# A change to a kernel

A Trainium2 kernel in raw Bass. Each change is traced through the code before it is run; then its result is given, and at the end why.

## The inputs

From the reference program:

~~~python
D_MODEL = 2048
BATCH = 1
SEQ = 512
DEPTH = 1
DEC_BATCH = 8
DEC_SEQ = 8
PAST_LEN = 4096
PAGE_SIZE = 128
D_MIX = D_MODEL
D_CONV = D_MIX // 2
CONV_W = 3
ML_HEADS = 4
ML_DV = (D_MIX // 2) // ML_HEADS
ML_DK = ML_DV // 2
ML_CHUNK = 64
D_FF = ((8 * D_MODEL + 3 * 256 - 1) // (3 * 256)) * 256
EPS = 1e-6
_SPLITS = (D_CONV, D_CONV, D_CONV,
           ML_HEADS * ML_DK, ML_HEADS * ML_DK, ML_HEADS * ML_DV, ML_HEADS * ML_DV,
           ML_HEADS, ML_HEADS)
N_IN = sum(_SPLITS)
_SPLIT_IDX = [sum(_SPLITS[: i + 1]) for i in range(len(_SPLITS) - 1)]
kernel_name = "hybrid_shortconv_mlstm_step"
_drawn_inputs = setup_inputs
def setup_inputs(seed: int = 0) -> dict:
    key = jax.random.key(seed)
    ks = jax.random.split(key, 24)
    nrm = jax.random.normal
    f32 = jnp.float32
    return {
        "x_prompt": nrm(ks[0], (BATCH, SEQ, D_MODEL), f32),
        "x_sample": nrm(ks[1], (DEC_BATCH, DEC_SEQ, D_MODEL), f32),
        "state_conv": nrm(ks[2], (DEPTH, DEC_BATCH, CONV_W - 1, D_CONV), f32),
        "state_mlstm_C": 0.3 * nrm(ks[3], (DEPTH, DEC_BATCH, ML_HEADS, ML_DK, ML_DV), f32),
        "state_mlstm_n": 0.5 * nrm(ks[4], (DEPTH, DEC_BATCH, ML_HEADS, ML_DK), f32),
        "state_mlstm_m": 0.5 * nrm(ks[5], (DEPTH, DEC_BATCH, ML_HEADS), f32),
        "norm1_g": 1.0 + 0.02 * nrm(ks[6], (DEPTH, D_MODEL), f32),
        "w_in": nrm(ks[7], (DEPTH, D_MODEL, N_IN), f32) * D_MODEL ** -0.5,
        "b_igate": -2.0 + 0.1 * nrm(ks[8], (DEPTH, ML_HEADS), f32),
        "b_fgate": jnp.linspace(3.0, 6.0, ML_HEADS, dtype=f32)[None] + 0.1 * nrm(ks[9], (DEPTH, ML_HEADS), f32),
        "conv_w": nrm(ks[10], (DEPTH, CONV_W, D_CONV), f32) * CONV_W ** -0.5,
        "conv_out_g": 1.0 + 0.02 * nrm(ks[11], (DEPTH, D_CONV), f32),
        "mlstm_out_g": 1.0 + 0.02 * nrm(ks[12], (DEPTH, ML_HEADS * ML_DV), f32),
        "w_out": nrm(ks[13], (DEPTH, D_MIX, D_MODEL), f32) * D_MIX ** -0.5,
        "norm2_g": 1.0 + 0.02 * nrm(ks[14], (DEPTH, D_MODEL), f32),
        "w_ffn_gate": nrm(ks[15], (DEPTH, D_MODEL, D_FF), f32) * D_MODEL ** -0.5,
        "w_ffn_up": nrm(ks[16], (DEPTH, D_MODEL, D_FF), f32) * D_MODEL ** -0.5,
        "w_ffn_down": nrm(ks[17], (DEPTH, D_FF, D_MODEL), f32) * D_FF ** -0.5,
        "final_norm_g": 1.0 + 0.02 * nrm(ks[18], (D_MODEL,), f32),
    }
def setup_inputs(seed=0):
    import zlib
    import numpy as np
    out = dict(_drawn_inputs(seed))
    spreads = {}
    factors = {'conv_out_g': 4.746, 'mlstm_out_g': 8.0, 'norm2_g': 4.59, 'final_norm_g': 2.839}
    for name, (base, spread) in spreads.items():
        noise = np.random.default_rng([zlib.crc32(name.encode()), seed]).standard_normal(out[name].shape)
        drawn = base * np.exp(spread * noise) if base else spread * noise
        out[name] = __import__('jax').numpy.asarray(drawn.astype(out[name].dtype))
    for name, factor in factors.items():
        out[name] = (out[name] * factor).astype(out[name].dtype)
    return out
~~~

## The kernel

This version passes the check below. Parts that the changes do not touch are left out, as marked.

~~~python
from contextlib import ExitStack
import concourse.bass as bass
from concourse import mybir
P = 128
ALU = mybir.AluOpType
ACT = mybir.ActivationFunctionType
F32 = mybir.dt.float32
F32R = mybir.dt.float32r
EPS = 1e-6
XTW = 96
BLK_A, BLK_B = 4, 6
ds = bass.ds
class Chain:
    def __init__(self, eng, sem):
        self.eng, self.sem, self.n, self.terms = eng, sem, 0, []
# ... lines 16 to 20 left out
    def link(self, ins):
        ins.then_inc(self.sem, 1)
        self.n += 1
        self.eng.wait_ge(self.sem, self.value())
# ... lines 25 to 27 left out
    def leave(self, start, times, what):
        _, per = self.terms.pop()
        assert self.n - start == per, f"{what}: {self.n - start} links in a round"
        self.n = start + per * times
def hybrid_trunk_step(nc, x_prompt, x_sample, state_conv, state_C, state_n, state_m, norm1_g, w_in,
# ... lines 33 to 35 left out
    TP, D = x_prompt.shape[1], x_prompt.shape[2]
    NB, TS = x_sample.shape[0], x_sample.shape[1]
    T = TP + NB * TS
    HT = T // 2
    KT = D // P
    H, DK, DV = state_C.shape[2:]
    CW, DC = conv_w.shape[1:]
    NG = DC // P
# ... lines 44 to 46 left out
    CH = P
    NC = TP // CH
    SW = T - TP
    XT = T // XTW
    assert T % (2 * XTW) == 0 and DK == P and DV == 2 * P and GH == 2
    assert DC == KT * P // 2 and H * DV == DC and SW == 64 and NC * CH == TP and CW == 3
# ... lines 53 to 59 left out
    V_G1 = V_N + NB * H
    assert V_G1 + KT <= P
    TILES_H = 6 + 3 * GH
    I_OUT = 1 + H * TILES_H
    I_FFN = I_OUT + KT
# ... lines 65 to 76 stand in the diff
    GM = FT // GU
    DK4, DN = 4, 512
    NBD = D // DN
    KC = 2 * DK4
    FS = 2 * KT
    NCH, PPC = FS // KT, KT // 2
# ... lines 83 to 85 left out
    assert FT == GU * GM + 2 and FT - FS == NCD * KC + DK4 and NCD == 1
    BANK_A = (2, 3, 0)
    DOWN_BANK = (2, 3, 1, 4, 0, 5, 6, 7)
    with ExitStack() as ctx:
        sem = lambda name: ctx.enter_context(nc.semaphore(name))
# ... lines 91 to 114 left out
        ss_col = keep("ss_col", [P, XT])
        rstd_col = keep("rstd_col", [P, XT])
        X0 = used[0]
        xhi = keep("xhi", [P, 2 * KT, HT], F32R)
        xlo = keep("xlo", [P, 2 * KT, HT], F32R)
# ... lines 120 to 126 left out
        def region(start):
            pos = [R0 + start]
            def take(name, shape, dt=F32):
                t = at(name, shape, dt, pos[0])
                pos[0] += nbytes(shape)
                assert base + pos[0] <= nc.sbuf_usable_end, (name, base + pos[0])
                return t
            take.pos = pos
            return take
        take = region(0)
        xtok = take("xtok", [XTW, XT, D])
        vrows = take("vrows", [V_G1, P])
        g1_rows = take("g1_rows", [KT, P])
        srows = take("srows", [2 * NB, DC])
# ... lines 141 to 147 stand in the diff
        gate = take("gate", [XTW, XT, 2 * H])
        col = {n: take("col_" + n, [XTW, XT, H]) for n in ("ax", "e", "u", "d", "z", "ln", "rec", "lf")}
        take = region(0)
        row = {n: take("row_" + n, [H, T]) for n in ("li", "lf", "mask", "b", "m", "pre", "l")}
        mprev = take("mprev", [H, NC + NB])
        rows = take("rows", [P, T])
        assert take.pos[0] <= R0 + XB
        take = region(0)
# ... lines 156 to 158 left out
        take = region(XB)
# ... lines 160 to 176 left out
        assert base + R0 + 2 * XB <= nc.sbuf_usable_end
# ... lines 178 to 193 left out
        take = region(cg_at)
# ... lines 195 to 207 left out
        ophi = [at(f"ophi{j}", [P, GK, HT], F32R, a) for j, (a, _) in enumerate(op_at)]
        oplo = [at(f"oplo{j}", [P, GK, HT], F32R, b) for j, (_, b) in enumerate(op_at)]
        opraw = [at(f"opraw{j}", [P, GK, HT], F32, b) for j, (_, b) in enumerate(op_at)]
# ... lines 211 to 226 left out
        cacc = [at(f"cacc{j}", [P, 2, 2, HT], F32, a) for j, a in enumerate((W0 + 10 * OPB, TOP + 11648))]
        assert W0 + 10 * OPB + 4608 <= TOP
        x1t = [at("x1t0", [P, 5, P], F32, TOP + 32384), at("x1t1", [P, 5, P], F32, 2048)]
        HU_AT = (W0, W0 + 18432, W0 + 53248, W0 + 71680)
        hhi = [at(f"hhi{j}", [P, DK4, TP], F32R, a) for j, a in enumerate(HU_AT)]
        hlo = [at(f"hlo{j}", [P, DK4, TP], F32R, a + 8192) for j, a in enumerate(HU_AT)]
        hraw = [at(f"hraw{j}", [P, DK4, TP], F32, a + 8192) for j, a in enumerate(HU_AT)]
        hs = [at(f"hs{j}", [P, DK4, 2, SW], F32R, a + 16384) for j, a in enumerate(HU_AT)]
        hsraw = [at(f"hsraw{j}", [P, DK4, 2, SW], F32, a + 16384) for j, a in enumerate(HU_AT)]
        DW_AT = (X0 + 45056, W0 + 36864, X0, W0 + 71680)
        dwhi = [at(f"dwhi{j}", [P, DK4, DN], F32R, a) for j, a in enumerate(DW_AT)]
        dwlo = [at(f"dwlo{j}", [P, DK4, DN], F32R, a + 8192) for j, a in enumerate(DW_AT)]
        draw = [at(f"draw{j}", [P, DK4, DN], F32, a) for j, a in enumerate((X0 + 28672, X0 + 36864, X0 + 16384))]
# ... lines 240 to 247 left out
        x1_t = nc.dram_tensor("x1_t", [KT, P, T], F32, kind="Internal").ap()
        opr = nc.dram_tensor("opr", [5, P, GK, HT], F32, kind="Internal").ap()
        h_t = nc.dram_tensor("h_t", [FT - FS, P, T], F32, kind="Internal").ap()
        hop = nc.dram_tensor("hop", [7, P, FS // 2, HT], F32, kind="Internal").ap()
        cpart = nc.dram_tensor("cpart", [KT, P, T], F32, kind="Internal").ap()
        x1_tok = nc.dram_tensor("x1_tok", [T, D], F32, kind="Internal").ap()
        ps = ctx.enter_context(nc.psum_tensor("ps", [P, 8, 512], F32))
        ps_flat = ps.rearrange("p a b -> p (a b)")
        pair = lambda i: ps[:, 2 * (i % 2):2 * (i % 2) + 2, 0:HT]
        side = lambda bank, n=T: ps_flat[:, bank * 512:bank * 512 + n]
        side_halves = lambda bank: ps[:, bank:bank + 2, 0:HT]
        conv_pair = lambda i: side_halves(BLK_A + 2 * (i % 2))
        raw_in = [sem("raw_in0"), sem("raw_in1")]
        gained = sem("gained")
        halves_free = sem("halves_free")
# ... lines 263 to 274 stand in the diff
                             "m_ok", "pre_ok", "l_ok", "rows_hi_ok", "rows_lo_ok", "l_t"))
        sel_ok, bc_mm, bc_read = (sem(n) for n in ("sel_ok", "bc_mm", "bc_read"))
        w_exp, w_masked, pool_chain = sem("w_exp"), sem("w_masked"), sem("pool_chain")
        k_s_mm, kt_ok, p_ok, v0_t, v0_ok, v1_t, v1_ok = (
            sem(n) for n in ("k_s_mm", "kt_ok", "p_ok", "v0_t", "v0_ok", "v1_t", "v1_ok"))
        den_ok = sem("den_ok")
        u_mm, state_ok, num_mm, h_ok, us_mm, cs_ok, hsq_ok, hsum_ok, hs_mm, rh_in, rh_ok = (
            sem(n) for n in ("u_mm", "state_ok", "num_mm", "h_ok", "us_mm", "cs_ok", "hsq_ok", "hsum_ok",
                             "hs_mm", "rh_in", "rh_ok"))
        so_ok, ysq_ok, cs_in, c_out = (
            sem(n) for n in ("so_ok", "ysq_ok", "cs_in", "c_out"))
        ssc_ok, ssc_mm, rc_in, rc_ok, mix_heads, mix_hi, mix_lo = (
            sem(n) for n in ("ssc_ok", "ssc_mm", "rc_in", "rc_ok", "mix_heads", "mix_hi", "mix_lo"))
        tails_ok, tail_mm, rows_out = sem("tails_ok"), sem("tail_mm"), sem("rows_out")
        x1_ok, ss2_ok, ss2_mm, r2_in, r2_ok = (
            sem(n) for n in ("x1_ok", "ss2_ok", "ss2_mm", "r2_in", "r2_ok"))
        xsp_st, xres_in, x1_st, xg_ok, t_step, tsum_st, b11_hi, b11_lo, t1_hi, t1_lo = (
            sem(n) for n in ("xsp_st", "xres_in", "x1_st", "xg_ok", "t_step", "tsum_st", "b11_hi", "b11_lo",
                             "t1_hi", "t1_lo"))
        op_hi, op_lo = sem("op_hi"), sem("op_lo")
        g_raw = [sem(f"g_raw{j}") for j in range(6)]
        g_hi, g_lo, g_used, sum_ok = (sem(n) for n in ("g_hi", "g_lo", "g_used", "sum_ok"))
        p1c_ok, p5c_ok, u2c_ok, c11_ok, c22_ok, c12_ok, gz_ok, s_ok, sg_ok, c21_ok, hf_st = (
            sem(n) for n in ("p1c_ok", "p5c_ok", "u2c_ok", "c11_ok", "c22_ok", "c12_ok", "gz_ok", "s_ok",
                             "sg_ok", "c21_ok", "hf_st"))
        xtr_mm, x1t_ok = sem("xtr_mm"), sem("x1t_ok")
        x1t_st = [sem("x1t_st0"), sem("x1t_st1")]
        c_in = [sem(f"c_in{j}") for j in range(2)]
        d_in = [sem(f"d_in{j}") for j in range(3)]
        h_in = [sem(f"h_in{j}") for j in range(3)]
        d_hi, d_lo, d_used, dh_hi, dh_lo, d_bank, d_read = (
            sem(n) for n in ("d_hi", "d_lo", "d_used", "dh_hi", "dh_lo", "d_bank", "d_read"))
        gain_ok, y_half, gfb_in, sq_ok, rf_in, rf_ok, y_ok = (
            sem(n) for n in ("gain_ok", "y_half", "gfb_in", "sq_ok", "rf_in", "rf_ok", "y_ok"))
        acc_in = [sem(f"acc_in{b}") for b in range(NBD)]
        dve_chain, out_done, small_out = sem("dve_chain"), sem("out_done"), sem("small_out")
# ... lines 311 to 315 left out
        def _(sp):
            def load(i, w_k, col, k_halves, first=False):
                for half, (k0, n) in enumerate(k_halves):
                    if not first:
                        sp.wait_ge(lo_done, 4 * (i - 2) + 2 * half + 2)
                        sp.sem_inc(halves_free, 1)
                    sp.dma_start(wraw[:, half, 0:n, :], w_k[:, ds(k0, n), ds(col, P)]).then_inc(raw_in[half], 16)
            full = ((0, 8), (8, 8))
            mix_order = ((MIX_K[0], 8), (MIX_K[8], 8))
# ... lines 325 to 336 stand in the diff
                        h * DV + COL_O, h * DV + (COL_O + P)]
                for g in range(GH):
                    cols += [h * (GH * P) + (c + g * P) for c in (COL_C, COL_X, COL_B)]
                for j, col in enumerate(cols):
                    load(i + j, w_in_k, col, full, first=first and j == 0)
                    if first and j == 0:
                        small_inputs()
            def small_inputs():
                def small(dst, src):
                    sp.dma_start(dst, src).then_inc(small_in, 16)
# ... lines 347 to 354 left out
                small(bias_c[:, 0:H], b_igate.to_broadcast([XTW, H]))
                small(bias_c[:, H:2 * H], b_fgate.to_broadcast([XTW, H]))
# ... lines 357 to 363 left out
            G_SRC = ((w_gate_k, 0), (w_up_k, 0), (w_up_k, GK), (w_gate_k, GK))
            def group_load(m, u, i):
                w_k, k0 = G_SRC[i]
                col = m * (GU * P) + u * P
                slot = (4 * u + i) % 6
                sp.dma_start(graw(slot), w_k[:, k0:k0 + GK, ds(col, P)]).then_inc(g_raw[slot], 16)
# ... lines 370 to 381 left out
            def block_load(d, i):
                k0 = d // PPC * KT + (0, 0, 1, 1)[i]
                col = (2 * (d % PPC) + (0, 1, 1, 0)[i]) * P
                slot = (4 * (FT + d) + i) % 6
                sp.dma_start(graw(slot), w_down_k[:, k0:k0 + KT - 1:2, col:col + P]).then_inc(g_raw[slot], 16)
# ... lines 387 to 397 left out
            def hidden_load(c, j):
                sp.wait_ge(g_used, 7 * (FT + c * PPC - 1) + j + 1)
                done = (d_in[j] if j < 2 else tok_in[j - 2])
                sp.dma_start(opraw[j][:], hop[HOP_ROW[j], :, c * GK:(c + 1) * GK, :]).then_inc(done, 16)
            def sum_load(d):
# ... lines 403 to 412 left out
                src = (x1_t if d < PPC else cpart)[j:j + 2]
                sp.dma_start(cacc[d % 2].rearrange("p n a t -> p n (a t)"), src.rearrange("k p t -> p k t")).then_inc(c_in[d % 2], 16)
            sp.wait_ge(w_used, 4 * I_OUT)
            sp.wait_ge(xsp_st, 16 * KT)
            group_loads(0, 0, first=True)
            sp.wait_ge(w_used, 4 * I_FFN)
            sp.wait_ge(tsum_st, 80 * (GK - 1))
            for j in range(5):
                sp.dma_start(opraw[j + 2][:, 0:GK - 1, :], opr[j][:, 0:GK - 1, :]).then_inc(tok_in[j], 16)
# ... lines 422 to 454 left out
            def down_load(n):
# ... lines 456 to 458 left out
                k0 = FS + c * KC + half * DK4
                sp.dma_start(draw[n % 3][:], w_down_k[:, k0:k0 + DK4, b * DN:(b + 1) * DN]).then_inc(d_in[n % 3], 16)
            def h_load(j):
                src = h_t[j * DK4:(j + 1) * DK4].rearrange("k p t -> p k t")
                sp.dma_start(hraw[j % 4][:], src[:, :, 0:TP]).then_inc(h_in[j], 16)
                sp.dma_start(hsraw[j % 4][:, :, 1, :], src[:, :, TP:T]).then_inc(h_in[j], 16)
# ... lines 465 to 486 left out
            for n, t in enumerate((0, 4, 1, 2, 3)):
# ... lines 488 to 496 left out
        def _(pe):
            halves = (0, 1)
            def gemm(i, hi, lo, ks, sizes, parts, ready=None, between={}):
# ... lines 500 to 502 left out
                for q, size in enumerate(sizes):
                    pe.wait_ge(lo_done, 4 * (i - 1) + q + 1)
                    for s in range(size):
# ... lines 506 to 509 left out
                        k, (out, first, last) = ks[n], where[n]
                        for moving in (hi, lo):
                            for a in halves:
                                pe.matmul(out[:, a, :], whi[:, q, s, :], moving[:, 2 * k + a, :],
                                          start=first and moving is hi, stop=False)
                        for a in halves:
                            mm = pe.matmul(out[:, a, :], wlo[:, q, s, :], hi[:, 2 * k + a, :],
                                           start=False, stop=last)
                        n += 1
                    mm.then_inc(w_used, 1)
            one = lambda out, lhsT, rhs, start=True, stop=True: pe.matmul(out, lhsT, rhs, start=start, stop=stop)
            def idle_work(n, bank=7):
                for _ in range(n):
                    pe.transpose(ps[:, bank, 0:P], ident[:], ident[:])
            pe.wait_ge(const_ok, 2)
            idle_work(IDLE_FIRST)
# ... lines 526 to 558 stand in the diff
                for t in range(XT):
                    mm = pe.transpose(ps[0:XTW, BLK_A, t * 4 * H:(t + 1) * 4 * H], zgf[:, t * XTW:(t + 1) * XTW],
                                      ident[0:4 * H, 0:4 * H])
                mm.then_inc(zg_t, 1)
                pe.wait_ge(small_in, 16 * SMALLS)
                pe.transpose(ps[:, BLK_A + 1, 0:V_G1], vrows[:], ident[0:V_G1, 0:V_G1])
# ... lines 565 to 568 left out
            def spread_rstd():
                pe.wait_ge(diag_ok, 1)
                for t in range(XT):
                    mm = one(ps[:, BLK_B + t // 3, (t % 3) * XTW:(t % 3 + 1) * XTW], ones[0:XTW, :], diag[:, t, :])
                mm.then_inc(rb_mm, 1)
            def gates_by_head():
                pe.wait_ge(lf_c_ok, 1)
                pe.wait_ge(rstd_ok, 1)
                for src, c0, bank in ((gate, 0, BLK_A), (col["lf"], 0, BLK_B)):
                    for t in range(XT):
                        mm = pe.transpose(ps[0:H, bank + t // 3, (t % 3) * XTW:(t % 3 + 1) * XTW],
                                          src[:, t, c0:c0 + H], ident[0:XTW, 0:XTW])
# ... lines 581 to 589 left out
            def head_tile(h, j, between={}):
                i = h * TILES_H + 1 + j
                gemm(i, xhi, xlo, heads, K_FULL, [(KT, pair(1 + j))], between=between)
# ... lines 593 to 595 left out
            def round_of_head(h, last):
# ... lines 597 to 611 left out
                for c in range(NC + 1):
                    n = CH if c < NC else SW
                    tok = slice(c * CH, c * CH + n)
# ... lines 615 to 621 left out
                def v_by_token(bank, src, done):
# ... lines 623 to 673 left out
                if not last:
# ... lines 675 to 707 left out
            def product(m, u, p, bank, start, ks=(0, GK)):
                slot = (7 * u + p) % 3
                pe.wait_ge(g_lo, m * (7 * GU) + (7 * u + p + 1))
                out = ps[:, bank, 0:HT]
# ... lines 712 to 715 left out
                              skip_group_check=True)
                    mm = pe.matmul(out, gw_ring[:, slot, 1, k, :], ophi[p][:, k, :], start=False, stop=k == GK - 1,
                                   skip_group_check=True)
                if ks[1] == GK:
                    mm.then_inc(g_used, 1)
# ... lines 721 to 727 stand in the diff
                mm.then_inc(g_used, 1)
            def turn_pair(d):
                pe.wait_ge(c21_ok, FT + d + 1)
                if d > PPC:
                    pe.wait_ge(x1t_ok, 2 * (d - PPC))
# ... lines 733 to 757 left out
            def first_group():
# ... lines 759 to 767 left out
                for p, bank, start, ready in ((2, bank_a, False, p1c_ok), (3, bank_b, True, None),
# ... lines 769 to 773 left out
                    product(0, 0, p, bank, start, (0, 4))
                    pe.wait_ge(op_lo, 3 * (p - 2) + 3)
                    product(0, 0, p, bank, start, (4, GK))
                    if p == 2:
                        norm_squares()
            def down_group(d):
# ... lines 780 to 782 left out
                for p, bank, start, ready, n in ((0, bank_a, True, c21_ok, g - 2), (1, bank_c, True, c12_ok, g),
# ... lines 784 to 787 left out
                    if d % PPC == 0:
                        whole_product(m, u, p, bank, start, d // PPC)
                    else:
                        if d % PPC == 1:
                            pe.wait_ge(op_lo, 15 + 14 * (d // PPC) + 2 * p + 2)
                        product(m, u, p, bank, start)
# ... lines 794 to 802 left out
            def down_block(x, n, j, t, start, stop):
                out = ps[:, DOWN_BANK[x % 8], :]
                s, w = j % 4, (n % 3 if n < NU - 1 else 3)
                for k in range(DK4):
                    if t < 4:
                        tok = slice(t * P, (t + 1) * P)
# ... lines 809 to 860 left out
        def _(act):
            def hi(i, q, sizes=K_FULL, gain=None):
                s0, n = sum(sizes[2 * (q // 2):q]), sizes[q]
                if gain is None:
                    act.wait_ge(raw_in[q // 2], i * 16)
                else:
                    act.wait_ge(gained, gain)
                act.wait_ge(w_used, 4 * (i - 1) + q + 1)
                act.activation(whi[:, q, 0:n, :], wraw[:, q // 2, s0:s0 + n, :], ACT.Copy).then_inc(hi_done, 1)
            act.dma_start(g1_rows[:], norm1_g.rearrange("l (k p) -> (l k) p", p=P)).then_inc(g1_in, 16)
# ... lines 871 to 896 stand in the diff
            act.activation(rstd_col[0:XTW, :], ss_col[0:XTW, :], ACT.Sqrt).then_inc(rstd_c_ok, 1)
            hi(2, 0, gain=5)
            act.wait_ge(ax_ok, 1)
            act.activation(col["e"][:], col["ax"][:], ACT.Exp, scale=-1.0).then_inc(e_ok, 1)
            act.wait_ge(u_ok, 1)
            act.activation(col["ln"][:], col["u"][:], ACT.Ln).then_inc(ln_ok, 1)
            hi(2, 1, gain=6)
            act.wait_ge(m_ok, 1)
            act.activation(rows[64:64 + H, :], row["m"][:], ACT.Exp, scale=-1.0).then_inc(rows_ok, 1)
            hi(2, 2, gain=7)
            hi(2, 3, gain=8)
# ... lines 908 to 910 left out
            hi(3, 0, gain=9)
            act.activation(rows_hi[:], rows[:], ACT.Copy).then_inc(rows_hi_ok, 1)
            hi(3, 1, gain=10)
            hi(3, 2, gain=11)
# ... lines 915 to 919 left out
            hi(3, 3, gain=12)
            def mix_high(n):
                k = MIX_K[n]
                act.activation(mixhi[:, 2 * k:2 * k + 2, :], mixf[:, 2 * k:2 * k + 2, :],
                               ACT.Copy).then_inc(mix_hi, 1)
            def round_of_head(h, last):
                i = h * TILES_H + 1
                hv = h + 1
                def quarter(j, q):
                    n = i + (j + 1)
                    if last and j == TILES_H - 1:
                        out_hi(0, q)
                    else:
                        hi(n, q, gain=4 * (n - 1) + q + 1)
# ... lines 934 to 958 left out
                act.activation(kf[:], h0[:], ACT.Square)
                act.activation(qf[:], h1[:], ACT.Square).then_inc(hsq_ok, 1)
# ... lines 961 to 966 left out
                act.activation(sqy[:], mixf[:, ds(h * 4, 2), :], ACT.Square).then_inc(ysq_ok, 1)
# ... lines 968 to 997 left out
                act.activation(sqy[:], mixf[:, ds(h * 4 + 2, 2), :], ACT.Square).then_inc(ysq_ok, 1)
# ... lines 999 to 1021 left out
            def pair_done(m):
                act.wait_ge(t_step, m * 4 + 4)
                act.activation(ophi[1][:, ds(m, 1), :], tsum[:, 3:4, :], ACT.Copy).then_inc(t1_hi, 1)
# ... lines 1025 to 1030 left out
            def out_tile(m, p, nxt, before=None, follow=None, last=False):
# ... lines 1032 to 1043 left out
                if p == 0:
                    act.wait_ge(xg_ok, n + 1)
                    act.activation(ophi[0][:, ds(m, 1), :], xg[:, 0, 0:1, :], ACT.Copy).then_inc(b11_hi, 1)
                if last:
                    act.wait_ge(t_step, m * 4 + 1)
                    act.activation(ophi[1][:, m:m + 1, :], tsum[:, 3:4, :], ACT.Copy).then_inc(t1_hi, 1)
                act.activation(sq2[:], x1[:], ACT.Square).then_inc(sq_ok, 1)
# ... lines 1051 to 1074 left out
            def product_hi(m, u, p, early=False):
# ... lines 1076 to 1081 left out
                act.activation(gw_ring[:, (7 * u + p) % 3, 0], source(u, p), ACT.Copy).then_inc(g_hi, 1)
            def whole_copy(m, u, p):
                if p in SUM_OF:
                    act.wait_ge(sum_ok, m * (4 * GU) + (4 * u + SUM_OF[p]))
                else:
                    raw_ready(m, u, RAW_OF[p])
                act.wait_ge(g_used, m * (7 * GU) + (7 * u + p - 2))
                act.activation(gw_whole[:, (7 * u + p) % 3, 0], source(u, p), ACT.Copy).then_inc(g_hi, 1)
            last_pair = (tsum[:, 0:1, :], xg[:, 1, 0:1, :], tsum[:, 1:2, :], xg[:, 1, 1:2, :], tsum[:, 2:3, :])
# ... lines 1091 to 1097 stand in the diff
                g = m * GU + u
                act.wait_ge(g_used, m * (7 * GU) + (7 * u + p + 1))
                if not (isinstance(g, int) and g == 0):
                    act.wait_ge(read_ok, g)
                act.activation(to[:], ps[:, bank, 0:HT], ACT.Copy).then_inc(done, 1)
# ... lines 1103 to 1117 left out
            def group(m, u, first=False, root=False, last=False):
# ... lines 1119 to 1134 left out
                product_hi(m, u, 5)
                if last:
                    hidden_hi(0, 0)
                product_hi(m, u, 6)
                if last:
# ... lines 1140 to 1146 stand in the diff
                act.wait_ge(c21_ok, FT + d + 1)
                j = 2 * (d % PPC)
                act.dma_start(cpart[j:j + 2].rearrange("k p t -> p k t"), cacc[d % 2].rearrange("p n a t -> p n (a t)")).then_inc(tsum_st if d % 2 else x1_st, 16)
            def turned_out(d):
                for n in range(2):
# ... lines 1152 to 1155 left out
                    act.activation(x1t[n][:, 0:4, :], ps[:, 5 + 2 * n, :].rearrange("p (t c) -> p t c", c=P), ACT.Copy)
                    act.activation(x1t[n][0:SW, 4, :], ps[0:SW, 6, n * P:(n + 1) * P], ACT.Copy).then_inc(x1t_ok, 1)
                for n in range(2):
                    i = 2 * (d - PPC) + n
                    act.wait_ge(x1t_ok, i + 1)
                    col = slice(i * P, (i + 1) * P)
# ... lines 1162 to 1205 left out
            out_tile(KT // 2 - 1, 1, begin, last=True)
            act.wait_ge(t_step, 4 * GK)
            act.wait_ge(w_used, 4 * I_FFN)
# ... lines 1209 to 1231 left out
            for g in range(FS // GU * GU, FT):
                group(g // GU, g % GU, last=g == FT - 1)
            for d in range(NCH * PPC):
                down_group(d)
            def down_hi(n):
                act.wait_ge(d_in[n % 3], 16 * (n // 3 + 1) + (16 * NCH if n % 3 < 2 else 0))
# ... lines 1238 to 1241 left out
                act.activation(dwhi[n % 3 if n < NU - 1 else 3][:], draw[n % 3][:], ACT.Copy).then_inc(d_hi, 1)
            def h_hi(j):
                act.wait_ge(h_in[j], 32)
                act.activation(hhi[j % 4][:], hraw[j % 4][:], ACT.Copy)
                act.activation(hs[j % 4][:, :, 0, :], hsraw[j % 4][:, :, 1, :], ACT.Copy).then_inc(dh_hi, 1)
# ... lines 1247 to 1259 left out
            def square(place, n, t, b):
                act.wait_ge(d_read, X_END + place * NBD + b + 1)
                act.wait_ge(sq_ok, KT + n)
                r = slice(0, SW) if t == SAMPLE else slice(0, P)
                act.activation(junk[r], acc[r, t, b * DN:(b + 1) * DN], ACT.Square,
                               accum_out=ssd[r, t, b:b + 1]).then_inc(sq_ok, 1)
            def root(n, t):
                r = slice(0, SW) if t == SAMPLE else slice(0, P)
# ... lines 1268 to 1270 left out
            for n, t in enumerate(order):
                for b in range(NBD):
                    square(n + 1, n * NBD + b, t, b)
# ... lines 1274 to 1280 left out
            act.activation(ylast[:, 0:D // 2], ylast[:, 0:D // 2], ACT.Copy, scale=ssr[:, 3:4]).then_inc(y_half, 1)
            act.wait_ge(y_half, 1)
            act.dma_start(y_prompt.rearrange("l t d -> (l t) d")[3 * P:TP, 0:D // 2], ylast[:, 0:D // 2]).then_inc(out_done, 16)
            act.wait_ge(small_out, 16 * 6)
        @block.gpsimd
        def _(pool):
            pool.memset(ident[:], 0.0).then_inc(const_ok, 1)
# ... lines 1288 to 1294 stand in the diff
                for part, src in ((0, xhi), (1, xlo)):
                    pool.dma_start(xsp[:, part, k:k + 2, :].rearrange("p k t -> p (k t)"),
                                       src[:, 2 * k:2 * k + 4, :].bitcast(F32).rearrange("p a b -> p (a b)")).then_inc(xsp_st, 16)
            for h in range(H):
                pool.wait_ge(w_exp, h + 1)
# ... lines 1300 to 1322 left out
            for b in range(NBD):
                col = slice(b * DN, (b + 1) * DN)
# ... lines 1325 to 1327 left out
        def _(dve):
# ... lines 1329 to 1331 left out
            tt, ts, stt = dve.tensor_tensor, dve.tensor_scalar, dve.scalar_tensor_tensor
            def gain(i, q, col):
# ... lines 1334 to 1337 left out
            def low(i, q, sizes=K_FULL):
                s0, n = sum(sizes[2 * (q // 2):q]), sizes[q]
                dve.wait_ge(hi_done, 4 * (i - 1) + q + 1)
                tt(wlo[:, q, 0:n, :], wraw[:, q // 2, s0:s0 + n, :], whi[:, q, 0:n, :].bitcast(F32),
                   ALU.subtract).then_inc(lo_done, 1)
            def split(i, q, col=None, sizes=K_FULL):
                if col is not None:
                    if q == 0:
                        gain(i, 0, col)
                    if q < 3:
                        gain(i, q + 1, col)
                low(i, q, sizes)
            def split_out(i, q):
                if q in (1, 2):
                    gain(i, q + 1, V_MIX - NG)
                low(i, q)
            def tile_done(i):
                dve.wait_ge(w_used, 4 * i + 4)
            def to_rms(out, total, n):
                link(ts(out, total, 1.0 / n, EPS, ALU.mult, ALU.add))
            link(dve.memset(gw[:].bitcast(F32), 0.0))
            dve.memset(ones[:], 1.0)
            dve.wait_ge(g1_t, 1)
            dve.tensor_copy(vecs[:, V_G1:V_G1 + KT], ps[:, 0, 0:KT]).then_inc(tile_read, 1)
# ... lines 1362 to 1395 stand in the diff
            dve.wait_ge(rstd_c_ok, 1)
            for t in range(XT):
                ins = ts(diag[:, t, :], ident[0:XTW, 0:XTW], rstd_col[0:XTW, t:t + 1], None, ALU.mult)
            ins.then_inc(diag_ok, 1)
            dve.wait_ge(zg_t, 1)
            dve.wait_ge(small_in, 16 * SMALLS)
            link(dve.tensor_copy(zc[:], ps[0:XTW, BLK_A, 0:XT * 4 * H].rearrange("p (t c) -> p t c", c=4 * H)))
            link(tt(gate[:], zc[:, :, 0:2 * H], zc[:, :, 2 * H:4 * H], ALU.add))
            link(tt(gate[:], gate[:], rstd_col[0:XTW, :].unsqueeze(2).to_broadcast([XTW, XT, 2 * H]), ALU.mult))
            link(tt(gate[:], gate[:], bias_c[:].unsqueeze(1).to_broadcast([XTW, XT, 2 * H]), ALU.add))
            f = gate[:, :, H:2 * H]
            stt(col["ax"][:], f, -1.0, f, ALU.mult, ALU.max).then_inc(ax_ok, 1)
            split(2, 0, V_G1)
# ... lines 1409 to 1412 left out
            link(ts(r["d"][:], r["u"][:], 1.0, None, ALU.subtract))
# ... lines 1414 to 1420 left out
            stt(r["lf"][:], f, 0.0, r["z"][:], ALU.min, ALU.subtract).then_inc(lf_c_ok, 1)
            dve.wait_ge(vec_t, 1)
            dve.tensor_copy(vecs[:, 0:V_G1], ps[:, BLK_A + 1, 0:V_G1])
            dve.tensor_copy(conv_state[:], ps[:, BLK_A + 1, P:2 * P].rearrange("p (g r) -> p g r", r=16))
            split(2, 1, V_G1)
            dve.wait_ge(rb_mm, 1)
            dve.tensor_copy(rstd[:], side_halves(BLK_B)).then_inc(rstd_ok, 1)
            dve.wait_ge(rstd_ok, 1)
# ... lines 1429 to 1440 left out
            ins = dve.tensor_tensor_scan(r["m"][:, 0:TP], r["lf"][:, 0:TP], r["li"][:, 0:TP], 0.0, ALU.add, ALU.max)
            for b in range(NB):
                s = slice(TP + b * TS, TP + (b + 1) * TS)
                ins = dve.tensor_tensor_scan(r["m"][:, s], r["lf"][:, s], r["li"][:, s], m0[:, b:b + 1],
                                             ALU.add, ALU.max)
            ins.then_inc(m_ok, 1)
            dve.wait_ge(m_ok, 1)
            split(2, 2, V_G1)
            tile_done(1)
            stt(qf[:], pair(1), QS, rstd[:], ALU.mult, ALU.mult).then_inc(tile_read, 1)
            split(2, 3, V_G1)
# ... lines 1452 to 1454 left out
            tt(r["l"][:], r["li"][:], r["b"][:], ALU.subtract).then_inc(l_ok, 1)
            tt(rows[0:H, :], r["b"][:], r["m"][:], ALU.subtract).then_inc(row_a_ok, 1)
# ... lines 1457 to 1463 left out
            tt(rows_lo[:], rows[:], rows_hi[:].bitcast(F32), ALU.subtract).then_inc(rows_lo_ok, 1)
# ... lines 1465 to 1479 left out
            def round_of_head(h, last):
# ... lines 1481 to 1490 left out
                def evac(ins):
                    ins.then_inc(tile_read, 1)
# ... lines 1493 to 1526 left out
                def v_evac(half, bank, ok):
                    cols = slice(half * P, (half + 1) * P)
                    dve.tensor_copy(vt[:, 0:NC, cols], ps[:, bank, :].rearrange("p (c v) -> p c v", v=P))
                    dve.tensor_copy(vt[0:SW, NC, cols], ps[0:SW, bank + 1, 0:P]).then_inc(ok, 1)
# ... lines 1531 to 1571 left out
                def conv_sum(g):
# ... lines 1573 to 1582 left out
                    ins = tt(cv[:], cv[:], rstd[:], ALU.mult)
                    if last and g == 1:
                        ins.then_inc(tails_ok, 1)
# ... lines 1586 to 1606 left out
                for c in range(1, NC):
                    ins = ts(qn[:, c * CH:(c + 1) * CH], qa[:, c * CH:(c + 1) * CH], cst[:, c - 1, DV:DV + 1],
                             None, ALU.mult)
                ins.then_inc(state_ok, 1)
# ... lines 1611 to 1624 left out
                for j, hh in ((0, flat(h0)), (1, flat(h1))):
                    tt(hh[:, 0:TP], ps[:, 4 + j, :], em[:, 0:TP], ALU.mult)
                    ins = tt(hh[:, TP:T], ps[:, 7, j * SW:(j + 1) * SW], em[:, TP:T], ALU.mult)
                ins.then_inc(h_ok, 1)
# ... lines 1629 to 1635 left out
                for b in range(NB):
                    ins = stt(cs[:, b, :], cs[:, b, :], sc[:, NC + b:NC + b + 1],
                              ps[:, 4 + b // 2, (b % 2) * DV:(b % 2 + 1) * DV], ALU.mult, ALU.add)
                ins.then_inc(cs_ok, 1)
# ... lines 1640 to 1659 left out
                for j, hh in ((0, h0), (1, h1)):
                    link(stt(hh[:], hh[:], gml[:, j:j + 1], rh[:], ALU.mult, ALU.mult))
                    ins = tt(mixf[:, ds(h * 4 + (2 * NG + 2 * j), 2), :], hh[:], so[:, j], ALU.mult)
                if last:
                    ins.then_inc(mix_heads, 1)
# ... lines 1665 to 1696 left out
            def mix_low(n):
                k = MIX_K[n]
                dve.wait_ge(mix_hi, n + 1)
                tt(mixlo[:, 2 * k:2 * k + 2, :], mixf[:, 2 * k:2 * k + 2, :],
                   mixhi[:, 2 * k:2 * k + 2, :].bitcast(F32), ALU.subtract).then_inc(mix_lo, 1)
# ... lines 1702 to 1724 left out
            def first_low(m):
                dve.wait_ge(b11_hi, m + 1)
                tt(oplo[0][:, ds(m, 1), :], xg[:, 0, 0:1, :], ophi[0][:, ds(m, 1), :].bitcast(F32),
                   ALU.subtract).then_inc(b11_lo, 1)
# ... lines 1729 to 1731 left out
            def first_sum(m):
# ... lines 1733 to 1736 left out
                tt(tsum[:, 3, :], xg[:, 0, 1, :], xg[:, 0, 0, :], ALU.subtract).then_inc(t_step, 1)
            def later_sums(m):
                tt(tsum[:, 1, :], xg[:, 1, 1, :], xg[:, 0, 1, :], ALU.subtract).then_inc(t_step, 1)
                dve.wait_ge(t_step, m * 4 + 2)
                tt(tsum[:, 0, :], xg[:, 1, 1, :], tsum[:, 3, :], ALU.subtract).then_inc(t_step, 1)
                dve.wait_ge(t_step, m * 4 + 3)
                tt(tsum[:, 2, :], xg[:, 1, 0, :], tsum[:, 0, :], ALU.subtract).then_inc(t_step, 1)
            def second_low(m):
                dve.wait_ge(t1_hi, m + 1)
                tt(oplo[1][:, ds(m, 1), :], tsum[:, 3:4, :], ophi[1][:, ds(m, 1), :].bitcast(F32),
                   ALU.subtract).then_inc(t1_lo, 1)
# ... lines 1748 to 1779 left out
            def weight_sum(m, u, n):
# ... lines 1781 to 1788 left out
                elif n == 2:
                    raw_ready(m, u, 0)
                    dve.wait_ge(sum_ok, before + 1)
                    tt(a21, a11, a21, ALU.subtract).then_inc(sum_ok, 1)
                elif n == 3:
                    dve.wait_ge(sum_ok, before + 2)
                    dve.wait_ge(g_lo, split_before + 1)
                    tt(a11, wsum[:], a11, ALU.subtract).then_inc(sum_ok, 1)
                else:
# ... lines 1798 to 1800 left out
                    tt(wsum[:], a12, a11, ALU.subtract).then_inc(sum_ok, 1)
            def product_low(m, u, p):
                dve.wait_ge(g_hi, m * (7 * GU) + (7 * u + p + 1))
                slot = (7 * u + p) % 3
                tt(gw_ring[:, slot, 1], source(u, p), gw_ring[:, slot, 0].bitcast(F32), ALU.subtract).then_inc(g_lo, 1)
            last_pair = (tsum[:, 0:1, :], xg[:, 1, 0:1, :], tsum[:, 1:2, :], xg[:, 1, 1:2, :], tsum[:, 2:3, :])
            def operand_low(j):
                last = GK - 1
                for n, (k0, k1, src) in enumerate(((last, GK, last_pair[j]), (0, 4, opraw[j + 2][:, 0:4, :]),
                                                   (4, last, opraw[j + 2][:, 4:last, :]))):
                    dve.wait_ge(op_hi, 3 * j + n + 1)
                    tt(oplo[j + 2][:, k0:k1, :], src, ophi[j + 2][:, k0:k1, :].bitcast(F32),
                       ALU.subtract).then_inc(op_lo, 1)
# ... lines 1814 to 1871 left out
            def pair_sum(m, u, n):
# ... lines 1873 to 1877 left out
                tt(out, a, b, ALU.subtract).then_inc(t_step, 1)
# ... lines 1879 to 1922 left out
            def hidden_low(c, j):
                dve.wait_ge(g_used, 7 * (FT + c * PPC) + j + 1)
                for n, (k0, k1) in enumerate(((0, 4), (4, GK))):
                    dve.wait_ge(op_hi, 15 + 14 * c + 2 * j + n + 1)
                    tt(oplo[j][:, k0:k1, :], opraw[j][:, k0:k1, :], ophi[j][:, k0:k1, :].bitcast(F32),
                       ALU.subtract).then_inc(op_lo, 1)
# ... lines 1929 to 1934 left out
            def add_block(d, n):
                g = FT + d
                bank_a = BANK_A[g % 3]
                block, bank, used, done = (((0, 0), 1, 4, c11_ok), ((1, 1), bank_a, 5, c22_ok),
# ... lines 1939 to 1943 left out
                tt(a, ps[:, bank, 0:HT], a, ALU.add).then_inc(done, 1)
# ... lines 1945 to 2023 left out
            def down_low(n):
                dve.wait_ge(d_hi, n + 1)
                w = n % 3 if n < NU - 1 else 3
                tt(dwlo[w][:], draw[n % 3][:], dwhi[w][:].bitcast(F32), ALU.subtract).then_inc(d_lo, 1)
            def h_low(j):
# ... lines 2029 to 2031 left out
                tt(hs[s][:, :, 1, :], hsraw[s][:, :, 1, :], hs[s][:, :, 0, :].bitcast(F32),
                   ALU.subtract).then_inc(dh_lo, 1)
# ... lines 2034 to 2091 left out
            def normed(n, t):
                dve.wait_ge(rf_ok, n + 1)
                r = rows_of(t)
                stt(acc[r, t, :], acc[r, t, :], ssr[r, t:t + 1], gfb[r], ALU.mult, ALU.mult).then_inc(y_ok, 1)
# ... lines 2096 to 2126 left out
def kernel(**inputs):
# ... lines 2128 to 2131 left out
    xp, xs = inputs["x_prompt"].shape, inputs["x_sample"].shape
    _, nb, heads, dk, dv = inputs["state_mlstm_C"].shape
# ... lines 2134 to 2147 left out
~~~

## The check

Each version is built for the chip and then run in the instruction-level simulator with its race detector on. The run must end, and the outputs must be finite and agree with the reference within bounds. A version can fail by a data race, a semaphore race, a deadlock, NaN or inf, wrong values, a read of memory that it has not written, or a refusal by the build. The simulator fills memory that was never written with NaN and refuses most reads of bytes that still belong to an earlier tile. The race detector takes semaphore waits and drains, with what follows from them, as order. Queue order serves between TensorE's matmuls and transposes, except in the row-tile case below; on another engine it does not order a compute instruction's write after an earlier compute instruction's read, whatever the distance. It also counts as data races, when nothing orders them, two engines on one PSUM bank and 32-partition quadrant, reads included; two matmuls from different row tiles of one tiling mode into one bank and quadrant; and two Pool instructions in which different Q7 cores both read or both write the same 16 partitions, the cores being counted from each operand's start partition. A wait on an engine's compute instruction covers its earlier compute instructions. Most reads of SBUF or PSUM bytes last written under another tensor's name are refused, padding included.

## Change 1, to the kernel above

~~~diff
--- before.py
+++ after.py
@@ -65,12 +65,11 @@
     K_FULL = (4, 4, 4, 4)
     assert sum(K_FULL) == KT
     MIX_K = tuple(range(NG, KT)) + tuple(range(NG))
-    X_PIECES = ((0, 2), (2, 2), (4, 4), (8, 4), (12, 4))
+    XU = 2 * XT
+    KU = KT // 2
     SMALLS = 10
-    SQ_ACT = 4
-    IDLE_FIRST, IDLE_X, IDLE_PIECE = 6, 14, (2, 8)
-    X_LAST = {k0 + n - 1: b for b, (k0, n) in enumerate(X_PIECES)}
-    assert sum(n for _, n in X_PIECES) == KT
+    SQ_ACT = 3
+    IDLE_FIRST, IDLE_X = 6, 10
     QS = float(DK) ** -0.5
     GK = KT // 2
     GU = 6
@@ -141,7 +140,7 @@
         gw_raw = take("gw_raw", [P, KT, 2 * H])
         gw = take("gw", [P, KT, P], F32R)
         diag = take("diag", [XTW, XT, XTW])
-        ss_part = take("ss_part", [XTW, XT, len(X_PIECES)])
+        ss_part = take("ss_part", [XTW, XT, 1])
         zg = take("zg", [4 * H, 2, HT])
         bias_c = take("bias_c", [XTW, 2 * H])
         zc = take("zc", [XTW, XT, 4 * H])
@@ -263,12 +262,12 @@
         hi_done, lo_done = sem("hi_done"), sem("lo_done")
         w_used = sem("w_used")
         tile_read = sem("tile_read")
-        tok_in = [sem(f"tok_in{b}") for b in range(len(X_PIECES))]
+        tok_in = [sem(f"tok_in{b}") for b in range(XT)]
         g1_in, gw_in, small_in = sem("g1_in"), sem("gw_in"), sem("small_in")
         const_ok, xt_done, rows_ok = sem("const_ok"), sem("xt_done"), sem("rows_ok")
         x_hi, x_lo, g1_t, vec_t = (sem(n) for n in ("x_hi", "x_lo", "g1_t", "vec_t"))
-        gw_g, gw_hi, gw_lo, ss_ok, diag_ok, rb_mm, rb_rec, rstd_c_ok, rstd_ok = (
-            sem(n) for n in ("gw_g", "gw_hi", "gw_lo", "ss_ok", "diag_ok", "rb_mm", "rb_rec", "rstd_c_ok",
+        gw_hi, gw_lo, ss_ok, diag_ok, rb_mm, rb_rec, rstd_c_ok, rstd_ok = (
+            sem(n) for n in ("gw_hi", "gw_lo", "ss_ok", "diag_ok", "rb_mm", "rb_rec", "rstd_c_ok",
                              "rstd_ok"))
         zg_t, lf_c_ok, gates_t, row_a_ok, ax_ok, e_ok, u_ok, ln_ok, m_ok, pre_ok, l_ok, rows_hi_ok, rows_lo_ok, l_t = (
             sem(n) for n in ("zg_t", "lf_c_ok", "gates_t", "row_a_ok", "ax_ok", "e_ok", "u_ok", "ln_ok",
@@ -325,12 +324,10 @@
             xp = x_prompt.rearrange("l t d -> (l t) d")
             xs = x_sample.rearrange("b t d -> (b t) d")
             last = TP - (XT - 1) * XTW
-            for b, (k0, n) in enumerate(X_PIECES):
-                c = slice(k0 * P, (k0 + n) * P)
-                sp.dma_start(xtok[:, 0:XT - 1, c],
-                             xp[0:TP - last, c].rearrange("(t p) d -> p t d", p=XTW)).then_inc(tok_in[b], 16)
-                sp.dma_start(xtok[0:last, XT - 1, c], xp[TP - last:TP, c]).then_inc(tok_in[b], 16)
-                sp.dma_start(xtok[last:XTW, XT - 1, c], xs[:, c]).then_inc(tok_in[b], 16)
+            for t in range(XT - 1):
+                sp.dma_start(xtok[:, t, :], xp[t * XTW:(t + 1) * XTW, :]).then_inc(tok_in[t], 16)
+            sp.dma_start(xtok[0:last, XT - 1, :], xp[TP - last:TP, :]).then_inc(tok_in[XT - 1], 16)
+            sp.dma_start(xtok[last:XTW, XT - 1, :], xs[:, :]).then_inc(tok_in[XT - 1], 16)
             def head(h, first=False):
                 i = h * TILES_H + 1
                 cols = [h * DK + COL_Q, h * DK + COL_K, h * DV + COL_V, h * DV + (COL_V + P),
@@ -526,33 +523,29 @@
             pe.wait_ge(g1_in, 16)
             pe.transpose(ps[:, 0, 0:KT], g1_rows[:], ident[0:KT, 0:KT]).then_inc(g1_t, 1)
             idle_work(IDLE_X)
-            def gates(k):
-                pe.wait_ge(x_lo, k + 1)
-                for moving in (xhi, xlo):
-                    for a in range(2):
+            def gates(a):
+                pe.wait_ge(x_lo, XU // 2 * (a + 1))
+                for k in range(KT):
+                    for moving in (xhi, xlo):
                         mm = pe.matmul(pair(0)[:, a, :], gw[:, k, :], moving[:, 2 * k + a, :],
                                        start=k == 0 and moving is xhi, stop=k == KT - 1 and moving is xlo)
-                if k % 4 == 3:
-                    mm.then_inc(w_used, 1)
-            piece = {k0: b for b, (k0, _) in enumerate(X_PIECES)}
-            for k in range(KT):
-                if k >= 3:
-                    pe.wait_ge(x_lo, k - 2)
-                if k in piece:
-                    if 0 < piece[k] < 3:
-                        idle_work(IDLE_PIECE[piece[k] - 1], 2 * (k % 3 + 1))
-                    pe.wait_ge(tok_in[piece[k]], 16 * 3)
-                for t in range(XT):
-                    p0 = 2 * (k % 3 + 1) + t // 3
-                    mm = pe.transpose(ps[:, p0, (t % 3) * XTW:(t % 3 + 1) * XTW],
+                    if k % KU == KU - 1:
+                        mm.then_inc(w_used, 1)
+            for n in range(XU):
+                t, kh = n // 2, n % 2
+                if n >= 3:
+                    pe.wait_ge(x_lo, n - 2)
+                if kh == 0:
+                    pe.wait_ge(tok_in[t], 16 if t < XT - 1 else 32)
+                for i in range(KU):
+                    k = kh * KU + i
+                    mm = pe.transpose(ps[:, 2 + 2 * (n % 3) + i // 4, (i % 4) * XTW:(i % 4 + 1) * XTW],
                                       xtok[:, t, k * P:(k + 1) * P], ident[0:XTW, 0:XTW])
                 mm.then_inc(xt_done, 1)
-                if k == 3:
-                    pe.wait_ge(gw_lo, 1)
-                if k >= 3:
-                    gates(k - 3)
-            for k in range(KT - 3, KT):
-                gates(k)
+                if n == XU - 4:
+                    pe.wait_ge(gw_lo, 2)
+                    gates(0)
+            gates(1)
             def gates_by_token():
                 pe.wait_ge(tile_read, 2)
                 zgf = flat(zg)
@@ -721,7 +714,7 @@
             def whole_product(m, u, p, bank, start, c):
                 slot = (7 * u + p) % 3
                 pe.wait_ge(g_lo, m * (7 * GU) + (7 * u + p + 1))
-                pe.wait_ge(d_in[p] if p < 2 else tok_in[p - 2], 16 * (c + 1) + (0 if p < 2 else 64))
+                pe.wait_ge(d_in[p] if p < 2 else tok_in[p - 2], 16 * (c + 1) + (0 if p < 2 else 32))
                 for k in range(GK):
                     mm = pe.matmul(ps[:, bank, 0:HT], gw_whole[:, slot, 0, k, :], opraw[p][:, k, :],
                                    start=start and k == 0, stop=k == GK - 1, skip_group_check=True)
@@ -871,26 +864,25 @@
             act.dma_start(gw_raw[:], w_in_k[:, :, COL_G:COL_G + 2 * H]).then_inc(gw_in, 16)
             act.wait_ge(const_ok, 2)
             act.activation(rstd_col[:, 0:1], ident[:, 0:1], ACT.Copy)
-            act.wait_ge(gw_g, 1)
+            act.wait_ge(gw_lo, 1)
             act.activation(gw[:, :, 0:2 * H], gw_raw[:], ACT.Copy).then_inc(gw_hi, 1)
-            def square(b, t):
-                k0, n = X_PIECES[b]
-                x = xtok[:, t, k0 * P:(k0 + n) * P]
-                act.activation(x, x, ACT.Square, accum_out=ss_part[:, t, b:b + 1]).then_inc(ss_ok, 1)
-            squares = []
-            for k in range(KT):
-                p0 = 2 * (k % 3 + 1)
-                act.wait_ge(xt_done, k + 1)
-                act.activation(xhi[:, 2 * k:2 * k + 2, :], ps[:, p0:p0 + 2, 0:HT], ACT.Copy).then_inc(x_hi, 1)
-                if k in X_LAST:
-                    squares += [(X_LAST[k], t) for t in range(SQ_ACT)]
-                if squares:
-                    square(*squares.pop(0))
-                if k in (KT - 4, KT - 2):
-                    q = (k - (KT - 4)) // 2
-                    hi(1, q, gain=q + 1)
-            for b, t in squares:
-                square(b, t)
+            def square(t):
+                x = xtok[:, t, :]
+                act.activation(x, x, ACT.Square, accum_out=ss_part[:, t, 0:1]).then_inc(ss_ok, 1)
+            def unit(n):
+                t, kh = n // 2, n % 2
+                cols = slice((t % 3) * XTW, (t % 3 + 1) * XTW)
+                own = lambda v: v.rearrange("p (h b k a) t -> p h b k a t", h=2, b=2, a=2)[:, kh, :, :, t // 3, cols]
+                bank = 2 + 2 * (n % 3)
+                return ps[:, bank:bank + 2, 0:4 * XTW].rearrange("p b (k t) -> p b k t", t=XTW), own
+            for n in range(XU):
+                src, own = unit(n)
+                act.wait_ge(xt_done, n + 1)
+                act.activation(own(xhi), src, ACT.Copy).then_inc(x_hi, 1)
+                if n in (5, 7):
+                    hi(1, n // 2 - 2, gain=n // 2 - 1)
+            for t in range(SQ_ACT):
+                square(t)
             hi(1, 2, gain=3)
             hi(1, 3, gain=4)
             act.wait_ge(rb_rec, 1)
@@ -1091,7 +1083,7 @@
             def operand_last_hi(j):
                 act.activation(ophi[j + 2][:, GK - 1:GK, :], last_pair[j], ACT.Copy).then_inc(op_hi, 1)
             def operand_hi(j):
-                act.wait_ge(tok_in[j], 16 * 3 + 16)
+                act.wait_ge(tok_in[j], 16 * 2)
                 for k0, k1 in ((0, 4), (4, GK - 1)):
                     act.activation(ophi[j + 2][:, k0:k1, :], opraw[j + 2][:, k0:k1, :], ACT.Copy).then_inc(op_hi, 1)
             def keep_copy(m, u, p, to, bank, read_ok, done):
@@ -1140,7 +1132,7 @@
                     hidden_hi(0, 1)
                 h_store(m, u)
             def hidden_hi(c, j):
-                act.wait_ge(d_in[j] if j < 2 else tok_in[j - 2], 16 * (c + 1) + (0 if j < 2 else 64))
+                act.wait_ge(d_in[j] if j < 2 else tok_in[j - 2], 16 * (c + 1) + (0 if j < 2 else 32))
                 for k0, k1 in ((0, 4), (4, GK)):
                     act.activation(ophi[j][:, k0:k1, :], opraw[j][:, k0:k1, :], ACT.Copy).then_inc(op_hi, 1)
             def sum_store(d):
@@ -1288,7 +1280,7 @@
             pool.wait_ge(const_ok, 1)
             pool.affine_select(out=ident[:], in_=ident[:], compare_op=ALU.not_equal, fill=1.0, base=0,
                                pattern=[[-1, P]], channel_multiplier=1).then_inc(const_ok, 1)
-            pool.wait_ge(xt_done, KT)
+            pool.wait_ge(xt_done, XU)
             pool.memset(qz[:], 0.0).then_inc(const_ok, 1)
             def spill(h, j):
                 k = h * (KT // H) + 2 * j
@@ -1362,34 +1354,34 @@
             dve.wait_ge(tile_read, 1)
             dve.wait_ge(gw_in, 16)
             g1 = vecs[:, V_G1:V_G1 + KT].unsqueeze(2).to_broadcast([P, KT, 2 * H])
-            tt(gw_raw[:], gw_raw[:], g1, ALU.mult).then_inc(gw_g, 1)
+            tt(gw_raw[:], gw_raw[:], g1, ALU.mult).then_inc(gw_lo, 1)
+            dve.wait_ge(gw_lo, 1)
             dve.wait_ge(gw_hi, 1)
             tt(gw[:, :, 2 * H:4 * H], gw_raw[:], gw[:, :, 0:2 * H].bitcast(F32), ALU.subtract).then_inc(gw_lo, 1)
             dve.memset(ssq_c[:], 0.0)
-            def square(b, t):
-                k0, n = X_PIECES[b]
-                x = xtok[:, t, k0 * P:(k0 + n) * P]
-                return stt(x, x, 1.0, x, ALU.mult, ALU.mult, accum_out=ss_part[:, t, b:b + 1])
-            squares = []
-            for k in range(KT):
-                p0 = 2 * (k % 3 + 1)
-                dve.wait_ge(x_hi, k + 1)
-                tt(xlo[:, 2 * k:2 * k + 2, :], ps[:, p0:p0 + 2, 0:HT],
-                   xhi[:, 2 * k:2 * k + 2, :].bitcast(F32), ALU.subtract).then_inc(x_lo, 1)
-                if k in X_LAST:
-                    squares += [(X_LAST[k], t) for t in range(SQ_ACT, XT)]
-                if squares and k % 2:
-                    square(*squares.pop(0))
-                if k in (KT - 4, KT - 2):
-                    split(1, (k - (KT - 4)) // 2, V_G1)
-            for b, t in squares:
-                ins = square(b, t)
+            def square(t):
+                x = xtok[:, t, :]
+                return stt(x, x, 1.0, x, ALU.mult, ALU.mult, accum_out=ss_part[:, t, 0:1])
+            def unit(n):
+                t, kh = n // 2, n % 2
+                cols = slice((t % 3) * XTW, (t % 3 + 1) * XTW)
+                own = lambda v: v.rearrange("p (h b k a) t -> p h b k a t", h=2, b=2, a=2)[:, kh, :, :, t // 3, cols]
+                bank = 2 + 2 * (n % 3)
+                return ps[:, bank:bank + 2, 0:4 * XTW].rearrange("p b (k t) -> p b k t", t=XTW), own
+            for n in range(XU):
+                src, own = unit(n)
+                dve.wait_ge(x_hi, n + 1)
+                tt(own(xlo), src, own(xhi).bitcast(F32), ALU.subtract).then_inc(x_lo, 1)
+                if n in (5, 7):
+                    split(1, n // 2 - 2, V_G1)
+            for t in range(SQ_ACT, XT):
+                ins = square(t)
             link(ins)
             tile_done(0)
             dve.tensor_copy(zg[:], pair(0)[0:4 * H]).then_inc(tile_read, 1)
             split(1, 2, V_G1)
             split(1, 3, V_G1)
-            dve.wait_ge(ss_ok, len(X_PIECES) * SQ_ACT)
+            dve.wait_ge(ss_ok, SQ_ACT)
             link(dve.tensor_reduce(ss_col[0:XTW, :], ss_part[:], mybir.AxisListType.X, ALU.add))
             to_rms(ss_col[0:XTW, :], ss_col[0:XTW, :], D)
             dve.reciprocal(ss_col[0:XTW, :], ss_col[0:XTW, :]).then_inc(rb_rec, 1)
~~~

### Trace

1. Hunks in order.
   - Constants: X_PIECES goes; XU=12, KU=8, SQ_ACT 4→3, IDLE_PIECE goes.
   - ss_part shrinks to [96,6,1].
   - tok_in grows from 5 to 6 semaphores; gw_g goes.
   - SP loads xtok by token block, not by column piece.
   - PE: transposes by unit n (12 units, banks 2..7), gates by half a (banks 0 and 1).
   - whole_product, operand_hi and hidden_hi: tok_in constants.
   - ACT: gw wait, x_hi by unit, squares of blocks 0..2, hi(1,0) and hi(1,1) at n=5 and 7.
   - Pool: xt_done XU.
   - DVE: gw_lo counted twice, x_lo by unit, squares of blocks 3..5, ss_ok count.

2. Shapes. T=512+64=576, HT=288, XT=6, KT=16, last=512-480=32. SP fills blocks 0..4 with 96 rows each (prompt rows 0..479). Block 5 takes prompt rows 480..511 on partitions 0..31 and 64 sample rows on partitions 32..95. All of xtok is written. tok_in[0..4] reach 16 and tok_in[5] reaches 32. PE waits `16 if t < XT - 1 else 32`, the full count in each case, so the two DMAs sharing tok_in[5] cannot satisfy it early.

3. Later tok_in users. Their indices are j in 0..4 (`tok_in[j]` in the five operand loads, and `tok_in[j - 2]` for j up to 6). The base is 16, and the operand load makes 32: `act.wait_ge(tok_in[j], 16 * 2)` matches. hidden_load round c then gives 32+16(c+1), which is what whole_product and hidden_hi now ask. Index 5, with base 32, is not met by the printed users. Semaphores: one added, one removed.

4. Transpose destinations. Unit n is (t=n//2, kh=n%2); column block i goes to bank 2+2(n%3)+i//4 at (i%4)*96. The last column is 384 of 512, inside the bank. n=0 uses banks 2,3; n=1 uses 4,5; n=2 uses 6,7; n=3 returns to 2,3 after `pe.wait_ge(x_lo, n - 2)` = 1, unit 0's subtraction. That instruction waited on x_hi 1, so both readers have left the banks. n=11 waits x_lo 9, unit 8, on the same banks. ACT reads a unit before DVE does, by x_hi, so no two engines meet in a bank. idle_work writes bank 7 from PE only, before n=2, with K=128 at row position 0.

5. Does `own` address the right xhi rows? The row is ((h*2+b)*4+k)*2+a, so kt=8*kh+4b+k and a=t//3, giving 2*kt+a. Source bank offset b and column group k give kt=kh*8+i. Columns (t%3)*96 of half a cover all 288. Both sides are [128,2,4,96]: three free dimensions, which the three 3-D patterns of a tensor_tensor hold. Only one input of the subtract is in PSUM. The twelve units are disjoint and cover xhi and xlo.

6. Gate weights. DVE multiplies gw_raw (gw_lo 1); ACT waits on 1 and writes gw columns 0:2H (gw_hi); DVE waits on both and writes 2H:4H (gw_lo 2). The memset of gw was linked earlier. PE waits `gw_lo, 2`, so it cannot start after the first increment. That wait also covers DVE's read of bank 0 into vecs, before gates(0) overwrites bank 0.

7. gates(0) runs after unit 8's transposes and waits x_lo 6, units 0..5 being token blocks 0..2, exactly half a=0. gates(1) waits x_lo 12. Each half is one accumulation group in its own bank, start at k=0 with xhi and stop at k=15 with xlo. w_used rises at k=7 and 15 of each half: 4 in all, as tile_done(0) and later `4 * (i - 1)` terms need.

8. Could ACT's hi(1,0) at n=5 close a cycle? It waits w_used 1, from gates(0), and gained 1. PE needs for n=8 x_lo 6, DVE's unit 5, which precedes split(1,0) and needs only x_hi 6, issued before hi. So PE passes units 6, 7 and 8 (x_lo 4, 5, 6), then gates(0) makes w_used 2. DVE's split issues gain(1,0) and gain(1,1) and then waits hi_done 1, so gained reaches 2 without ACT. gain's inner lines are left out; the weight load it needs is the unwaited first one. hi(1,0) proceeds. At n=7, hi(1,1) needs w_used 2 and gained 2: both present. No cycle; one unit later for gates(0) would have stalled it.

9. hi(1,2) needs w_used 3, from gates(1) at x_lo 12. ACT has done all twelve units by then, and DVE's unit 11 needs only x_hi 12; split(1,1) gave gained 3. DVE goes on through its squares to tile_done(0) (w_used 4), and split(1,2) makes gained 4 before its low. SP's load of tile 2 waits lo_done 2, reached at split(1,1). No hang here either.

10. Squares overwrite xtok in place. ACT starts them after `act.wait_ge(xt_done, 12)`, which follows every transpose. DVE starts after x_hi 12, set by an ACT instruction behind that same wait. ACT has blocks 0..2, DVE 3..5; ss_part columns are distinct. DVE waits on its last square by link and on `ss_ok, SQ_ACT` = 3 for ACT's, before the reduce. The ss_ok wait also precedes the row buffers that reuse xtok. Row buffers total about 18.5 KB, inside xtok's 49152 bytes, so ss_part's shrink of at most 96 bytes changes no overlap there.

11. The reduce takes [96,6,1] to [96,6] along X, a one-element sum per block: the block's total. Shapes agree on the printed page. Every ss_part element is written by an accumulator output.

12. Pool's qz memset waits xt_done 12, all transposes; before it was all 16. Gate reads of gw remained outstanding after that point before too, and so did squares of xtok. gw_raw's reads still lie behind gw_lo 2 in PE order ahead of unit 11.

13. After the phase, banks 2..7 go to head tiles and gate transposes; PE's x_lo 12 wait in gates(1) covers the last reads. zg's copy of banks 0 and 1 follows w_used 4, and gates_by_token waits tile_read 2. The gemms read xhi and xlo behind the same wait.

14. Weighing: no fault found. The riskiest new access is hi(1,0) at n=5 depending on gates(0); `if n == XU - 4` with x_lo 6 closes it. Residual doubt lies in the size-1 reduce and in lines left out. A pass is the forecast.

Verdict before the run: it passes the check (chance of passing: 88 in 100).

### Result

The version read memory that it had not written, or went out of bounds.

~~~text
RuntimeError: Attempt to read data for sbuf tensor xtok_65 (id: 22) accessed memory that's potentially conflicting with
  - qz_127 (line 93, 
~~~

## Trying a fix

The message, cut after "(line 93, ", names a read of `xtok_65` (id 22) on bytes that `qz_127` now conflicts with. Pool issues `pool.memset(qz[:], 0.0)` after `pool.wait_ge(xt_done, XU)`, which of the reads of `xtok` covers only the transposes. The change moved every square behind twelve units: ACT squares blocks 0..2 and DVE blocks 3..5 afterwards, each reading whole rows of `xtok`. Previously, early column pieces were squared during the loop; `xt_done` 16 followed `x_lo` 13 and hence those squares. `qz` likely lay in such columns. Step 12 treats the late squares as unchanged. The repair must order the memset after the squares that read the bytes of `qz`. `rb_rec` 1 does: its DVE reciprocal follows the linked last square and the `ss_ok` wait for ACT's three. `ss_ok` alone would miss DVE's.

~~~diff
--- before.py
+++ after.py
@@ -1282,4 +1282,5 @@
                                pattern=[[-1, P]], channel_multiplier=1).then_inc(const_ok, 1)
             pool.wait_ge(xt_done, XU)
+            pool.wait_ge(rb_rec, 1)
             pool.memset(qz[:], 0.0).then_inc(const_ok, 1)
             def spill(h, j):
~~~

The added wait puts the memset behind all six squares, the gate matmuls and the reduce, so no read of `xtok` can follow `qz`. `rb_rec` rises once and ACT already waits for 1, so no count moves. The new risk is a left-out wait for `const_ok` 3 that stands before the reciprocal, which would deadlock; the printed lines up to it ask for 2 at most. A second fault in the left-out overlays or the size-1 reduce may remain. A pass is likely. Chance of passing: 84 in 100.

The patched version passed the check.

The run confirms that ordering the memset behind `rb_rec` 1 suffices; the patched version was not run on a chip. The patch cures the fault. It orders more than the squares need, since `rb_rec` also follows the gate matmuls, the tile 1 splits and the reduce. The kept `xt_done` wait is implied by the new one. The columns of `qz` remain a guess at left-out lines. A wait for DVE's last square, beside `ss_ok` 3, would be tighter; that form was not run.

## Why change 1 failed

The rule is from the checker's description: most reads of bytes last written under another tensor's name are refused. The Trainium skill's overview states that the engines run in parallel and meet only through semaphores. Before the change, the `x_lo` waits in front of the last transposes put the early pieces' squares ahead of the memset. A chip's results could be wrong too: zeros would enter the sum of squares, or an in-place square would overwrite the zeroed `qz`.

The trace in hindsight. Step 12 met the place and closed it wrongly: squares of `xtok` outstanding at that point were excused with "and so did squares of `xtok`" in the passing kernel. Some squares were indeed outstanding there, but which ones was never counted.

There, 17 squares were covered, 11 of ACT's and 6 of DVE's: pieces 0 and 1 whole (columns 0 to 511), and piece 2 except block 3. Likely `qz` lay within those retired columns. In the changed version `xt_done` 12 covers no square.

The printed wait was the clue: `xt_done` tells Pool that PE has finished reading `xtok`, so a memset of `qz` behind it suggests shared bytes. Step 10 checked that squares follow the transposes and that the row buffers reusing `xtok` come after the squares, but it did not ask the same of `qz`.

Step 14's "no fault found" rests on that gap and is false.

To carry over. When a change moves reads of a buffer later, find every later write to another name in those bytes and check that it is still ordered after the moved reads. If the same wait stood in the passing kernel, count which reads it covered there.
